# A change to a kernel

A Trainium2 kernel in Tile for eight cores. Each change is traced through the code before it is run; then its result is given, and at the end why.

## The inputs

From the reference program:

~~~python
D_MODEL = 1024
BATCH = 1
SEQ = 1024
DEPTH = 1
N_HEADS = 16
HEAD_DIM = 64
MIX_WIDTH = N_HEADS * HEAD_DIM
N_MIXERS = 2
SB_Q_BLOCK = 128
MOBA_BLOCK = 256
MOBA_TOPK = 3
MOBA_Q_CHUNK = 32
REL_BUCKETS = 32
REL_MAX_DIST = 128
LN_EPS = 1e-5
DEEPNORM_ALPHA = (2.0 * DEPTH) ** 0.25
DEEPNORM_BETA = (8.0 * DEPTH) ** -0.25
NEG_INF = -1e30
kernel_name = "hybrid_stickbreak_moba_deepnorm"
_drawn_inputs = setup_float32
def setup_float32(seed: int = 0) -> dict:
    key = jax.random.key(0)
    kx, kin, kout, kg, kb, kr = jax.random.split(key, 6)
    x = jax.random.normal(kx, (BATCH, SEQ, D_MODEL), jnp.float32)
    w_in = jax.random.normal(kin, (DEPTH, D_MODEL, 4 * MIX_WIDTH), jnp.float32) * D_MODEL ** -0.5
    w_out = (jax.random.normal(kout, (DEPTH, MIX_WIDTH, D_MODEL), jnp.float32)
             * MIX_WIDTH ** -0.5 * DEEPNORM_BETA)
    ln_g = 1.0 + 0.02 * jax.random.normal(kg, (DEPTH, D_MODEL), jnp.float32)
    ln_b = 0.02 * jax.random.normal(kb, (DEPTH, D_MODEL), jnp.float32)
    rel_table = 0.2 * jax.random.normal(kr, (REL_BUCKETS, N_HEADS), jnp.float32)
    return {"x": x, "w_in": w_in, "w_out": w_out, "ln_g": ln_g, "ln_b": ln_b,
            "rel_table": rel_table}
def setup_float32(seed=0):
    import zlib
    import numpy as np
    out = dict(_drawn_inputs(seed))
    spreads = {}
    factors = {}
    for name, (base, spread) in spreads.items():
        noise = np.random.default_rng([zlib.crc32(name.encode()), seed]).standard_normal(out[name].shape)
        drawn = base * np.exp(spread * noise) if base else spread * noise
        out[name] = __import__('jax').numpy.asarray(drawn.astype(out[name].dtype))
    for name, factor in factors.items():
        out[name] = (out[name] * factor).astype(out[name].dtype)
    return out
def setup_inputs():
    return {k: jnp.asarray(v).astype(jnp.bfloat16) for k, v in setup_float32(0).items()}
~~~

## The kernel

This version passes the check below.

~~~python
from contextlib import ExitStack
import concourse.bass as bass
import concourse.tile as tile
from concourse import mybir
from concourse.kernels.custom_comms.operand import DstId, remote_transfer
from concourse.libnrt import PhysicalAddress, logical_to_physical_core_id
from concourse.replica_groups import get_dma_mask_from_physical
F32 = mybir.dt.float32
BF = mybir.dt.bfloat16
AF = mybir.ActivationFunctionType
ALU = mybir.AluOpType
ET = mybir.EngineType
ALPHA = 2.0 ** 0.25
EPS = 1e-5
CORES = [list(range(8))]
GROUPS = [(256, 512), (0, 256), (768, 1024), (512, 768)]
def input_shard_spec():
    return {}
def kernel(tc, ins, outs):
    nc = tc.nc
    x, w_in, w_out = ins["x"], ins["w_in"], ins["w_out"]
    out = outs[0]
    PS = bass.MemoryType.PSUM
    NG = len(GROUPS)
    with ExitStack() as es:
        cp = es.enter_context(tc.tile_pool(name="const", bufs=1))
        wp = es.enter_context(tc.tile_pool(name="work", bufs=1))
        ep = es.enter_context(tc.tile_pool(name="wexp", bufs=7))
        pp = es.enter_context(tc.tile_pool(name="psum", bufs=1, space=PS))
        uid = [0]
        def bank(i, shape, dt, name):
            uid[0] += 1
            return pp.tile(shape, dt, name=f"{name}{uid[0]}", offset=2048 * i)
        es.enter_context(tc.manual_schedule(engines={ET.PE, ET.Activation, ET.Pool, ET.SP, ET.DVE}))
        ident = cp.tile([128, 128], BF, name="ident")
        negone = cp.tile([128, 128], BF, name="negone")
        negtri = cp.tile([128, 128], BF, name="negtri")
        ones1 = cp.tile([128, 128], BF, name="ones1")
        nhalf = cp.tile([128, 1], F32, name="nhalf")
        warm = cp.tile([128, 512], BF, name="warm")
        nc.vector.memset(warm[:], 0.0)
        nc.vector.memset(ones1[:], 1.0)
        nc.vector.memset(negone[:], -1.0)
        nc.vector.memset(nhalf[:], -0.5)
        nc.gpsimd.affine_select(out=ident[:], in_=ones1[:], pattern=[[1, 128]], base=0,
                                channel_multiplier=-1, compare_op=ALU.is_equal, fill=0.0)
        nc.gpsimd.affine_select(out=negtri[:], in_=negone[:], pattern=[[-1, 128]], base=0,
                                channel_multiplier=1, compare_op=ALU.is_ge, fill=0.0)
        big = cp.tile([128, 4, 128], BF, name="big")
        keep = cp.tile([128, 4, 128], BF, name="keep")
        nc.vector.memset(big[:], 1e30)
        nc.gpsimd.affine_select(out=keep[:], in_=big[:], pattern=[[0, 4], [1, 128]], base=0,
                                channel_multiplier=-1, compare_op=ALU.is_gt, fill=0.0)
        wps = bank(0, [128, 512], F32, "wps")
        for _ in range(5):
            nc.tensor.matmul(wps[:], lhsT=warm[:, :128], rhs=warm[:], start=True, stop=True)
        xs = wp.tile([128, 2, 1024], BF, name="xs")
        xo = wp.tile([96, 1024], BF, name="xo")
        w = wp.tile([128, 4, 8, 128], BF, name="w")
        wo = wp.tile([128, 8, 4, 258], BF, name="wo")
        wv = w_in[0].rearrange("(c p) (t e) -> t p c e", p=128, t=4)
        dma = nc.sync.dma_start
        for r in range(2):
            dma(out=xs[:, r, :], in_=x[0][128 * r:128 * r + 128])
        pid = nc.sync.partition_id()
        apid = nc.scalar.partition_id()
        for i, (eng, p) in enumerate(((nc.scalar, apid), (nc.scalar, apid), (nc.sync, pid))):
            eng.dma_start(out=xo[32 * i:32 * i + 32, :], in_=x[0][bass.ds(p * 32 + 256 * (i + 1), 32), :])
        def load_w(t, parts=1):
            n = 8 // parts
            for i in range(parts):
                dma(out=w[:, t, n * i:n * i + n], in_=wv[t][:, n * i:n * i + n, bass.ds(pid * 128, 128)])
        load_w(0, 2)
        load_w(1, 2)
        split = []
        for a, b in GROUPS:
            rows = (b - a) // 8
            split.append((rows, 128 // rows))
        tot = {}
        for rows, nq in sorted(set(split)):
            fold_id = cp.tile([128, rows], F32, name=f"fid{nq}")
            nc.vector.tensor_reduce(out=fold_id[:], in_=ident[:].rearrange("p (k r) -> p r k", k=nq),
                                    axis=mybir.AxisListType.X, op=ALU.add)
            tot[nq] = cp.tile([128, 128], F32, name=f"tot{nq}")
            for q in range(nq):
                nc.vector.tensor_scalar(tot[nq][:, rows * q:rows * (q + 1)], fold_id[:], 1.0 / 1024, None, ALU.mult)
        mine, ev, ob, og = [], [], [], []
        for (a, b), (rows, nq) in zip(GROUPS, split):
            mine.append(wp.tile([128, 8, rows], BF, name=f"mine{a}"))
            ev.append(wp.tile([128, 8, rows], BF, name=f"ev{a}"))
            ob.append(wp.tile([128, 1024 // nq], BF, name=f"ob{a}"))
            og.append(wp.tile([rows, 8, 1024], BF, name=f"og{a}"))
        out_sems = [[2 * g + 1] for g in range(NG)]
        for g in range(NG):
            out_sems[g].append(2 * NG + 3 + g)
        mx = wp.tile([128, 96, 8], BF, name="mx")
        xg = [wp.tile([128, 256, 8], BF, name=f"xg{i}") for i in range(3)]
        cc = es.enter_context(tc.collective(replica_groups=CORES, sems=3 * NG + 5,
                                            shared_outs=[t[:] for t in ev + og + xg]))
        xT = [wp.tile([128, 4, 256], BF, name=f"xT{i}") for i in range(2)]
        qT = wp.tile([128, 1024], BF, name="qT")
        kT = wp.tile([128, 1024], BF, name="kT")
        gT = wp.tile([128, 1024], F32, name="gT")
        V = wp.tile([128, 8, 128], BF, name="V")
        nacc, nz = [0], [0]
        acc_at = [4]
        deferred = []
        def flush(n=1):
            for _ in range(min(n, len(deferred))):
                deferred.pop(0)()
        def acc_tile(shape, name):
            nacc[0] += 1
            return bank(acc_at[0] + nacc[0] % 2, shape, F32, name)
        def transpose_rb(r, hf):
            cols = slice(128 * r, 128 * r + 128)
            pT = bank(4 + 2 * r + hf, [128, 4, 128], BF, "pT")
            for i in range(4):
                dc = 4 * hf + i
                nc.tensor.transpose(pT[:, i, :], xs[:, r, 128 * dc:128 * dc + 128], ident[:])
            (nc.vector.tensor_copy if hf == 0 else nc.scalar.copy)(xT[hf][:, :, cols], pT[:])
        def transpose_own():
            for hf in range(2):
                pT = bank(2 + hf, [128, 4, 96], BF, "pO")
                for i in range(4):
                    dc = 4 * hf + i
                    nc.tensor.transpose(pT[:, i, :], xo[:, 128 * dc:128 * dc + 128], ident[0:96, 0:96])
                (nc.vector.tensor_copy if hf == 0 else nc.scalar.copy)(
                    mx[:, :, 4 * hf:4 * hf + 4], pT[:].rearrange("p d r -> p r d"))
            incs = []
            for i in range(3):
                incs.append(cc.remote_dma_broadcast_einops(
                    xg[i][:].rearrange("p (r j) d -> p r (j d)", r=8),
                    mx[:, 32 * i:32 * i + 32, :].rearrange("p j d -> p (j d)"),
                    remote_sem=cc.sems[2 * NG + i], repeat="R p f -> S p R f"))
            for i in range(3):
                cc.wait_inc(cc.sems[2 * NG + i], incs[i], acquire=[xg[i][:]])
        def xcols(p, dc):
            return xT[dc // 4][:, dc % 4, :] if p == 0 else xg[p - 1][:, :, dc]
        def xblock(r, dc):
            p, o = r // 2, r % 2
            return xT[dc // 4][:, dc % 4, 128 * o:128 * o + 128] if p == 0 else xg[p - 1][:, 128 * o:128 * o + 128, dc]
        def proj_T(t, dst, scale, p):
            acc = acc_tile([128, 256], "acc")
            for dc in range(8):
                nc.tensor.matmul(acc[:], lhsT=w[:, t, dc, :], rhs=xcols(p, dc), start=dc == 0, stop=dc == 7)
            nc.vector.tensor_scalar(dst[:, 256 * p:256 * p + 256], acc[:], scale, None, ALU.mult)
            flush()
        def proj_V(p):
            acc = acc_tile([128, 2, 128], "accv")
            for i in range(2):
                for dc in range(8):
                    nc.tensor.matmul(acc[:, i, :], lhsT=xblock(2 * p + i, dc), rhs=w[:, 2, dc, :],
                                     start=dc == 0, stop=dc == 7)
            nc.vector.tensor_scalar(V[:, 2 * p:2 * p + 2, :], acc[:], 0.5, None, ALU.mult)
            flush()
        def proj_G(p):
            proj_T(3, gT, 1.0, p)
        def proj_QK(p):
            proj_T(0, qT, 0.125, p)
            proj_T(1, kT, 1.0, p)
        def span(c, kb):
            lo = max(128 * kb, 512 * c)
            return lo, 512 * (c + 1) - lo
        sp, fold = {}, {}
        def softplus_steps(c, slots, at=None):
            work = []
            for kbs in slots:
                zt = bank((0, 2, 6)[nz[0] % 3] if at is None else at, [128, 2, 512], F32, "zs")
                nz[0] += 1
                off = 0
                for kb in kbs:
                    lo, n = span(c, kb)
                    for h in range(2):
                        nc.tensor.matmul(zt[:, h, off:off + n], lhsT=kT[64 * h:64 * h + 64, 128 * kb:128 * kb + 128],
                                         rhs=qT[64 * h:64 * h + 64, lo:lo + n], start=off == 0, stop=True,
                                         skip_group_check=True)
                    off += n
                work.append((kbs, zt, off))
            for kbs, zt, cols in work:
                s = wp.tile([128, 2, cols], BF, name=f"sp{c}_{kbs[0]}")
                nc.scalar.activation(s[:], zt[:, :, :cols], AF.Softplus)
                folds, off = [], 0
                for kb in kbs:
                    n = span(c, kb)[1]
                    if kb >= 4 * c:
                        nc.gpsimd.affine_select(out=s[:, :, off:off + 128], in_=s[:, :, off:off + 128],
                                                pattern=[[0, 2], [1, 128]], base=0, channel_multiplier=-1,
                                                compare_op=ALU.is_gt, fill=0.0)
                    sp[c, kb] = (s, off)
                    if kb > 0:
                        folds.append((c, kb, s, off, n))
                    off += n
                if folds:
                    deferred.append(lambda folds=folds: [fold_step(*f) for f in folds])
        def fold_step(c, kb, s, off, n):
            t = wp.tile([128, n], BF, name=f"fold{c}_{kb}")
            cols = slice(off, off + n)
            nc.vector.tensor_tensor(t[0:64, :], s[0:64, 0, cols], s[64:128, 0, cols], ALU.add)
            nc.vector.tensor_tensor(t[64:128, :], s[64:128, 1, cols], s[0:64, 1, cols], ALU.add)
            if kb < 4 * c + 3:
                prev = fold[c, kb]
                pn = prev.shape[1]
                nc.vector.tensor_tensor(t[:, n - pn:], t[:, n - pn:], prev[:], ALU.add)
            fold[c, kb - 1] = t
        wsum = cp.tile([128, 8], F32, name="wsum")
        wsj = wp.tile([128, 4, 256], BF, name="wsj")
        def row_sum_act(R):
            nc.scalar.activation(wsj[:], wo[:, R, :, 0:256], AF.Copy, accum_out=wsum[:, R:R + 1])
        def row_sum_dve(R):
            nc.vector.tensor_scalar(wsj[:], wo[:, R, :, 0:256], 1.0, None, ALU.mult, ALU.add,
                                    accum_out=wsum[:, R:R + 1])
        def row_sums_pool(a, b):
            add = nc.gpsimd.tensor_tensor
            t = wp.tile([128, b - a, 256], F32, name="wst")
            add(t[:], wo[:, a:b, 0, 0:256], wo[:, a:b, 1, 0:256], ALU.add)
            add(t[:], t[:], wo[:, a:b, 2, 0:256], ALU.add)
            add(t[:], t[:], wo[:, a:b, 3, 0:256], ALU.add)
            n = 128
            while n > 1:
                add(t[:, :, 0:n], t[:, :, 0:n], t[:, :, n:2 * n], ALU.add)
                n //= 2
            add(wsum[:, a:b], t[:, :, 0], t[:, :, 1], ALU.add)
        def mean_columns():
            hl = cp.tile([128, 8, 2], BF, name="whl")
            nc.gpsimd.tensor_scalar(wsum[:], wsum[:], 1.0 / 1024, None, ALU.mult)
            nc.gpsimd.tensor_copy(hl[:, :, 0], wsum[:])
            nc.gpsimd.tensor_tensor(hl[:, :, 1], wsum[:], hl[:, :, 0], ALU.subtract)
            for q in range(4):
                nc.gpsimd.tensor_copy(wo[:, :, q, 256:258], hl[:])
        xmn = cp.tile([128, NG], F32, name="xmn")
        px = cp.tile([128, NG], F32, name="px")
        def residual_sums():
            for g in range(NG):
                nc.vector.tensor_reduce(out=px[:, g:g + 1], in_=xres[g][:], axis=mybir.AxisListType.X, op=ALU.add)
        def residual_means():
            pm = bank(0, [128, 512], F32, "pmx")
            nc.tensor.matmul(pm[:, 0:NG], lhsT=tot[4][:], rhs=px[:], start=True, stop=True)
            nc.vector.tensor_scalar(xmn[:], pm[:, 0:NG], -ALPHA, None, ALU.mult)
        transpose_rb(0, 0)
        transpose_rb(0, 1)
        transpose_rb(1, 0)
        transpose_own()
        transpose_rb(1, 1)
        proj_QK(0)
        nc.vector.tensor_copy(w[0:1, 2, 0, 0:1], qT[0:1, 0:1])
        load_w(2)
        load_w(3)
        for R in range(8):
            dma(out=wo[:, R, :, 0:256], in_=w_out[0][128 * R:128 * R + 128, :].rearrange("p (q f) -> p q f", q=4))
        xres = []
        for a, b in GROUPS:
            rows = (b - a) // 8
            nq = 128 // rows
            xr = wp.tile([128, 1024 // nq], BF, name=f"xr{a}")
            for q in range(nq):
                dma(out=xr[rows * q:rows * (q + 1), :],
                    in_=x[0][bass.ds(pid * rows + a, rows), 1024 // nq * q:1024 // nq * (q + 1)])
            xres.append(xr)
        lngb = {}
        for rows, nq in sorted(set(split)):
            f = 1024 // nq
            lg = cp.tile([128, f], BF, name=f"lg{nq}")
            lb = cp.tile([128, f], BF, name=f"lb{nq}")
            for t, src in ((lg, ins["ln_g"]), (lb, ins["ln_b"])):
                for q in range(nq):
                    dma(out=t[rows * q:rows * (q + 1), :], in_=src[0:1, f * q:f * (q + 1)].broadcast_to([rows, f]))
            lngb[nq] = (lg, lb)
        proj_QK(1)
        proj_T(0, qT, 0.125, 2)
        softplus_steps(0, [(3, 2), (1,), (0,)])
        proj_T(1, kT, 1.0, 2)
        proj_QK(3)
        proj_V(3)
        softplus_steps(1, [(7, 6), (5,), (4,)])
        row_sum_act(0)
        row_sum_act(1)
        row_sums_pool(2, 5)
        proj_V(2)
        proj_V(1)
        proj_G(3)
        softplus_steps(1, [(3,), (2,), (1,)])
        proj_G(2)
        proj_G(1)
        softplus_steps(1, [(0,)], at=0)
        gate = wp.tile([128, 1024], F32, name="gate")
        th = wp.tile([128, 1024], F32, name="th")
        def make_tanh(a, b):
            nc.scalar.activation(th[:, a:b], gT[:, a:b], AF.Tanh, scale=0.5)
        def slots(g):
            return [(g, kb) for kb in range(GROUPS[g][1] // 128 - 2, -1, -2)]
        def geometry(g, k0):
            a, b = GROUPS[g]
            res, off = [], 0
            for kb in (k0, k0 + 1):
                lo = max(128 * kb, a)
                res.append((kb, lo, b - lo, off))
                off += b - lo
            return res, off
        ne = [0]
        def logits(batch, hook=None):
            zs = []
            for g, k0 in batch:
                a, b = GROUPS[g]
                c = a // 512
                zt = bank((2, 6, 4)[ne[0] % 3], [128, 2, 512], F32, "ze")
                ne[0] += 1
                zs.append(zt)
                geo, cols = geometry(g, k0)
                for kb, lo, n, off in geo:
                    for h in range(2):
                        hp = slice(64 * h, 64 * h + 64)
                        nc.tensor.matmul(zt[:, h, off:off + n], lhsT=kT[hp, 128 * kb:128 * kb + 128],
                                         rhs=qT[hp, lo:lo + n], start=off == 0, stop=False, skip_group_check=True)
                for kb, lo, n, off in geo:
                    clo = max(lo, 128 * (kb + 1))
                    if clo < b:
                        ft = fold[c, kb]
                        co = clo - (512 * (c + 1) - ft.shape[1])
                        for h in range(2):
                            hp = slice(64 * h, 64 * h + 64)
                            nc.tensor.matmul(zt[:, h, off + clo - lo:off + n], lhsT=negone[hp, :],
                                             rhs=ft[hp, co:co + b - clo], start=False, stop=False,
                                             skip_group_check=True)
            res = []
            for (g, k0), zt in zip(batch, zs):
                a, b = GROUPS[g]
                c = a // 512
                geo, cols = geometry(g, k0)
                for kb, lo, n, off in geo:
                    st, so = sp[c, kb]
                    so += lo - span(c, kb)[0]
                    for h in range(2):
                        nc.tensor.matmul(zt[:, h, off:off + n], lhsT=negtri[:], rhs=st[:, h, so:so + n],
                                         start=False, stop=off > 0, skip_group_check=True)
                if hook is not None:
                    hook()
                wt = ep.tile([128, 2, 512], BF, name="wt", tag="wt")
                nc.scalar.activation(wt[:, :, :cols], zt[:, :, :cols], AF.Exp)
                res.append((g, k0, wt))
            return res
        oaccs = {}
        def masks(items):
            for g, k0, wt in items:
                if k0 * 128 >= GROUPS[g][0]:
                    for _, _, _, off in geometry(g, k0)[0]:
                        nc.vector.tensor_tensor(wt[:, :, off:off + 128], wt[:, :, off:off + 128], keep[:, 0:2, :],
                                                ALU.min)
        def make_gate(a, b):
            nc.vector.scalar_tensor_tensor(gate[:, a:b], th[:, a:b], 1.0, gT[:, a:b], ALU.add, ALU.mult)
        def av(items):
            for g, k0, wt in items:
                a, b = GROUPS[g]
                if g not in oaccs:
                    oaccs[g] = bank((0, 1, 0, 6)[g], [128, 256], F32, "oacc")
                oacc = oaccs[g]
                geo, _ = geometry(g, k0)
                for kb, lo, n, off in reversed(geo):
                    first = kb == b // 128 - 1
                    pieces = [(0, 128), (128, n - 128)] if kb * 128 >= a and not first else [(0, n)]
                    for po, m in pieces:
                        o = lo - a + po
                        for h in range(2):
                            nc.tensor.matmul(oacc[64 * h:64 * h + 64, o:o + m], lhsT=V[:, kb, 64 * h:64 * h + 64],
                                             rhs=wt[:, h, off + po:off + po + m], start=first, stop=kb == 0,
                                             skip_group_check=True)
                if k0 == 0:
                    send_rows(g, oacc)
        def send_rows(g, oacc):
            a, b = GROUPS[g]
            nc.vector.tensor_tensor(mine[g][:].rearrange("p s f -> p (s f)"), oacc[:, :b - a],
                                    gate[:, a:b], ALU.mult)
            inc = cc.remote_dma_broadcast_einops(ev[g][:], mine[g][:], remote_sem=cc.sems[2 * g],
                                                 rearrange="R p S f -> S p R f", local_sem=cc.sems[3 * NG + 3])
            cc.wait_inc(cc.sems[2 * g], inc, acquire=[ev[g][:]])
        ys, hs, sqs, pms, rss = {}, {}, {}, {}, {}
        def out_proj(g, bk, steps=range(8)):
            rows, nq = split[g]
            if g not in ys:
                ys[g] = bank(bk, [128, 512], F32, "y")[:, 0:258]
            for R in steps:
                for q in range(nq):
                    nc.tensor.matmul(ys[g][rows * q:rows * (q + 1), :], lhsT=ev[g][:, R, :],
                                     rhs=wo[:, R, q, :], start=R == 0, stop=R == 7,
                                     tile_position=(0, rows * q))
        def stats(g):
            a, b = GROUPS[g]
            rows, nq = split[g]
            f = 1024 // nq
            y = ys[g]
            nm = cp.tile([128, 1], F32, name=f"nm{a}")
            nj = cp.tile([128, 2], F32, name=f"nj{a}")
            nc.vector.tensor_scalar(nj[:], y[:, f:f + 2], -1.0, xmn[:, g:g + 1], ALU.mult, ALU.add, accum_out=nm[:])
            h = wp.tile([128, f], F32, name=f"h{a}")
            nc.vector.scalar_tensor_tensor(h[:], xres[g][:], ALPHA, y[:, 0:f], ALU.mult, ALU.add)
            sq = wp.tile([128, f], F32, name=f"sq{a}")
            ss = cp.tile([128, 1], F32, name=f"ss{a}")
            nc.scalar.activation(sq[:], h[:], AF.Square, bias=nm[:], accum_out=ss[:])
            hs[g], sqs[g] = (h, nm), ss
        def variance(g, bk):
            pms[g] = bank(bk, [128, 512], F32, "pm")[:, 0:1]
            nc.tensor.matmul(pms[g], lhsT=tot[split[g][1]][:], rhs=sqs[g][:], start=True, stop=True)
        def rstd(g):
            vv = cp.tile([128, 1], F32, name=f"vv{GROUPS[g][0]}")
            rs = cp.tile([128, 1], F32, name=f"rs{GROUPS[g][0]}")
            nc.vector.tensor_scalar(vv[:], pms[g], EPS, None, ALU.add)
            nc.gpsimd.tensor_tensor(rs[:], vv[:], nhalf[:], ALU.pow)
            rss[g] = rs
        def center(g):
            h, nm = hs[g]
            c = wp.tile([128, h.shape[1]], F32, name=f"hc{GROUPS[g][0]}")
            nc.vector.scalar_tensor_tensor(c[:], h[:], nm[:], lngb[split[g][1]][0][:], ALU.add, ALU.mult)
            hs[g] = c
        def final_scale(g):
            lb = lngb[split[g][1]][1]
            nc.vector.scalar_tensor_tensor(ob[g][:], hs[g][:], rss[g][:], lb[:], ALU.mult, ALU.add)
        def part(mask, q, n):
            bits = [i for i in range(16) if mask >> i & 1]
            return sum(1 << i for i in bits[q::n])
        nparts = {}
        def own_rows(g):
            rows, nq = split[g]
            f = 1024 // nq
            for q in range(nq):
                nc.scalar.copy(og[g][:, 0, f * q:f * (q + 1)], ob[g][rows * q:rows * (q + 1), :])
        def rows_out(g, npart=1, copied=False):
            (a, b), (rows, nq) = GROUPS[g], split[g]
            f = 1024 // nq
            n = nq // npart
            nparts[g] = npart, not copied
            for arm in tc.SwitchCoreId([ET.Pool, ET.SP]):
                me = arm.logical % 8
                phys = [logical_to_physical_core_id(arm.logical - me + r, arm.node_id_4) for r in range(8)]
                cores = [get_dma_mask_from_physical(p, phys[0]) for p in phys]
                dst = PhysicalAddress.from_phys(phys[0], node_id=arm.node_id_4)
                sems = [cc.sems[i] for i in out_sems[g]]
                for k in range(npart if me or not copied else 0):
                    cc.remote_dma_fused([
                        remote_transfer(dst_ids=[DstId(rid=dst.rid, pnc=dst.pnc)],
                                        dma_engine_mask=part(cores[me], q - n * k, n),
                                        remote_sem=sems[k].sem, src=ob[g][rows * q:rows * (q + 1), :],
                                        dst=og[g][:, me, f * q:f * (q + 1)])
                        for q in range(n * k, n * (k + 1))], local_sem=cc.sems[3 * NG + 4])
                if g == NG - 1:
                    cc.wait_inc(cc.sems[3 * NG + 3], NG * nc.gpsimd.remote_dma_broadcast_local_sem_inc,
                                acquire_for_writing=[t[:] for t in mine], block_collective=True)
                    sends = sum(n for n, own in nparts.values() if me or own)
                    if sends:
                        cc.wait_inc(cc.sems[3 * NG + 4], sends * cores[me].bit_count(),
                                    acquire_for_writing=[t[:] for t in ob], block_collective=True)
                if me == 0:
                    for k in range(npart):
                        cols = slice(f * n * k, f * n * (k + 1))
                        cc.wait_inc(sems[k], sum(m.bit_count() for m in cores[copied:]), acquire=[og[g][:, copied:, cols]])
                        ov = out[0, a:b, cols].rearrange("(r p) f -> p r f", p=rows)
                        dma(out=ov, in_=og[g][:, :, cols])
        A, B, C, D = [slots(g) for g in range(4)]
        w0 = logits(A + B)
        acc_at[0] = 0
        row_sum_dve(5)
        row_sum_dve(6)
        proj_G(0)
        proj_V(0)
        flush(8)
        masks(w0)
        residual_sums()
        make_tanh(0, 512)
        row_sum_act(7)
        mean_columns()
        w1 = logits(C[:3])
        make_gate(0, 512)
        av(w0)
        masks(w1)
        make_tanh(512, 1024)
        w2 = logits([C[3], D[0], D[1]])
        residual_means()
        make_gate(512, 1024)
        out_proj(0, 1)
        stats(0)
        w3 = logits(D[2:])
        variance(0, 1)
        rstd(0)
        out_proj(1, 4, range(4))
        masks(w2)
        center(0)
        av(w1)
        av(w2[:1])
        final_scale(0)
        rows_out(0)
        out_proj(1, 4, range(4, 8))
        stats(1)
        av(w2[1:])
        av(w3)
        center(1)
        out_proj(2, 5, range(3))
        variance(1, 4)
        rstd(1)
        out_proj(2, 5, range(3, 8))
        stats(2)
        final_scale(1)
        rows_out(1)
        out_proj(3, 7)
        variance(2, 2)
        rstd(2)
        center(2)
        stats(3)
        variance(3, 3)
        rstd(3)
        final_scale(2)
        own_rows(2)
        rows_out(2, 2, True)
        center(3)
        final_scale(3)
        own_rows(3)
        rows_out(3, 2, True)
~~~

## The check

Each version is built for the chip and then run in the instruction-level simulator with its race detector on. The run must end, and the outputs must be finite and agree with the reference within bounds. A version can fail by a data race, a semaphore race, a deadlock, NaN or inf, wrong values, a read of memory that it has not written, or a refusal by the build. The simulator fills memory that was never written with NaN and refuses most reads of bytes that still belong to an earlier tile. Tile gives a tile its slot at its first write; tiles of one tag take their slots in the order in which the code first writes them, while other ready work may be reordered; a deadlock over slots is found when the kernel is built.

## Change 1, to the kernel above

~~~diff
--- before.py
+++ after.py
@@ -36,12 +36,12 @@
         negone = cp.tile([128, 128], BF, name="negone")
         negtri = cp.tile([128, 128], BF, name="negtri")
         ones1 = cp.tile([128, 128], BF, name="ones1")
-        nhalf = cp.tile([128, 1], F32, name="nhalf")
+        eps = cp.tile([128, 1], F32, name="eps")
         warm = cp.tile([128, 512], BF, name="warm")
         nc.vector.memset(warm[:], 0.0)
         nc.vector.memset(ones1[:], 1.0)
         nc.vector.memset(negone[:], -1.0)
-        nc.vector.memset(nhalf[:], -0.5)
+        nc.vector.memset(eps[:], EPS)
         nc.gpsimd.affine_select(out=ident[:], in_=ones1[:], pattern=[[1, 128]], base=0,
                                 channel_multiplier=-1, compare_op=ALU.is_equal, fill=0.0)
         nc.gpsimd.affine_select(out=negtri[:], in_=negone[:], pattern=[[-1, 128]], base=0,
@@ -399,12 +399,9 @@
         def variance(g, bk):
             pms[g] = bank(bk, [128, 512], F32, "pm")[:, 0:1]
             nc.tensor.matmul(pms[g], lhsT=tot[split[g][1]][:], rhs=sqs[g][:], start=True, stop=True)
-        def rstd(g):
-            vv = cp.tile([128, 1], F32, name=f"vv{GROUPS[g][0]}")
-            rs = cp.tile([128, 1], F32, name=f"rs{GROUPS[g][0]}")
-            nc.vector.tensor_scalar(vv[:], pms[g], EPS, None, ALU.add)
-            nc.gpsimd.tensor_tensor(rs[:], vv[:], nhalf[:], ALU.pow)
-            rss[g] = rs
+        def deviation(g):
+            rss[g] = cp.tile([128, 1], F32, name=f"sd{GROUPS[g][0]}")
+            nc.scalar.activation(rss[g][:], pms[g], AF.Sqrt, bias=eps[:])
         def center(g):
             h, nm = hs[g]
             c = wp.tile([128, h.shape[1]], F32, name=f"hc{GROUPS[g][0]}")
@@ -412,6 +409,7 @@
             hs[g] = c
         def final_scale(g):
             lb = lngb[split[g][1]][1]
+            nc.vector.reciprocal(rss[g][:], rss[g][:])
             nc.vector.scalar_tensor_tensor(ob[g][:], hs[g][:], rss[g][:], lb[:], ALU.mult, ALU.add)
         def part(mask, q, n):
             bits = [i for i in range(16) if mask >> i & 1]
@@ -478,7 +476,7 @@
         stats(0)
         w3 = logits(D[2:])
         variance(0, 1)
-        rstd(0)
+        deviation(0)
         out_proj(1, 4, range(4))
         masks(w2)
         center(0)
@@ -493,22 +491,22 @@
         center(1)
         out_proj(2, 5, range(3))
         variance(1, 4)
-        rstd(1)
+        deviation(1)
         out_proj(2, 5, range(3, 8))
+        final_scale(1)
+        rows_out(1, 2)
         stats(2)
-        final_scale(1)
-        rows_out(1)
+        center(2)
         out_proj(3, 7)
         variance(2, 2)
-        rstd(2)
-        center(2)
+        deviation(2)
         stats(3)
+        final_scale(2)
+        rows_out(2, 2, True)
         variance(3, 3)
-        rstd(3)
-        final_scale(2)
+        deviation(3)
+        center(3)
         own_rows(2)
-        rows_out(2, 2, True)
-        center(3)
         final_scale(3)
         own_rows(3)
         rows_out(3, 2, True)
~~~

### Trace

1. The diff, hunk by hunk.
   - Constants: `nhalf` [128,1] F32 set to -0.5 becomes `eps` [128,1] F32 set to `EPS`.
   - `rstd(g)` (DVE add, then Pool `pow`, tiles `vv` and `rs`) becomes `deviation(g)`: one ScalarE `AF.Sqrt` from PSUM `pms[g]`, bias `eps[:]`, into the F32 tile `sd{a}`.
   - `final_scale` gains an in-place DVE `reciprocal` on `rss[g]`.
   - The first call becomes `deviation(0)`.
   - The tail: `deviation(1)`; `final_scale(1)` moves before `stats(2)`; `rows_out(1)` becomes `rows_out(1, 2)`; `center(2)` moves before `out_proj(3, 7)`; `final_scale(2)` and `rows_out(2, 2, True)` move before `variance(3, 3)`; `center(3)` moves before `own_rows(2)`, which stays where it was.

2. Is the new arithmetic equal to the old? `tot` carries 1/1024, so `pms[g]` is the variance. The old form gives (var + EPS)^-0.5. The new form gives sqrt(1·var + EPS), then its reciprocal. The Trainium skill's ScalarE page gives `func(scale * in + bias)`, and it recommends the Sqrt-then-VectorE-reciprocal pairing. The measured sqrt error of 58 ULP in fp32 is negligible before a bf16 output. Values agree.

3. Are the operands legal? ScalarE may read PSUM. `pms[g]` is [128,1] F32, and `eps` is a [128,1] SBUF bias written by the `memset` at the top before any use. `reciprocal` runs SBUF to SBUF on DVE. No `nhalf`, `vv` or `rs` reference remains: `rstd` was the only reader, and its four calls are replaced by `deviation(0)` to `deviation(3)`. Closed.

4. Does `final_scale` read the deviation where it needs the inverse? Each g is scaled once, so the in-place reciprocal is applied once. The scalar operand `rss[g][:]` is written by DVE and read by the next DVE instruction, a hazard that needs a semaphore. Both accesses go through the same tile, so the dependency is visible and Tile emits the wait. Closed.

5. PSUM banks in the new order. `variance(1, 4)` reuses bank 4 after `stats(1)` has read `ys[1]`. `ys[2]` sits in bank 5, `ys[3]` in bank 7, `pms[2]` in bank 2 and `pms[3]` in bank 3. `deviation(g)` follows its `variance(g)` each time. The reader of `pms` moves from DVE to ACT on the same tile, so it is still tracked. No bank assignment changed. Closed.

6. Definitions before use in the tail. `final_scale(1)` needs `center(1)` (earlier) and `deviation(1)` (just before). `center(2)` needs `hs[2]` from `stats(2)`, directly above it with `rows_out` before that. `final_scale(2)` needs `center(2)` and `deviation(2)`: both precede. `center(3)` needs `stats(3)`: precedes. `final_scale(3)` needs `deviation(3)`: precedes. All hold.

7. `rows_out(1, 2)`: do the semaphores and counts fit? All groups have 256 rows, so rows = 32 and nq = 4; npart 2 gives n = 2. `out_sems[1]` is [3, 2·4+3+1] = [3, 12], within `sems=3 * NG + 5` = 17.
   - The users of index 12 are only group 1. xg uses 8 to 10, groups 0 to 3 have seconds 11 to 14, and 15 and 16 are the local ones.
   - For k = 0, q = 0, 1 the parts are bits[0::2] and bits[1::2]; for k = 1, q − 2 gives 0 and 1 again. Each fused send covers the whole mask of the core, so each `sems[k]` receives one full bit count per sender.
   - The wait is `sum(... for m in cores[0:])`, eight senders, because `copied` is False and core 0 also sends. It matches.
   - At g = 3, `sends` is the sum of npart: group 0 gives 1, group 1 now 2, groups 2 and 3 give 2 each, so 7 on the other cores. On core 0 only entries with `own` True count: 1 + 2 = 3. Core 0 issues 1 + 2 + 0 + 0 = 3. It matches.

8. Does core 0 have group 2's own rows before it stores them? With `copied=True`, the send loop is `range(npart if me or not copied else 0)`, so core 0 sends nothing to itself. The remote writes go to `og[g][:, me, ...]` with me = 1 to 7. The wait acquires `og[g][:, copied:, cols]`, that is slots 1 to 7 only. Slot 0 of `og[2]` has one writer, `own_rows(2)`: `nc.scalar.copy(og[g][:, 0, f * q:f * (q + 1)], ob[g][rows * q:rows * (q + 1), :])`.

9. Where is that writer now? The new sequence is `final_scale(2)`, `rows_out(2, 2, True)`, `variance(3, 3)`, `deviation(3)`, `center(3)`, `own_rows(2)`. The store is inside `rows_out`: `dma(out=ov, in_=og[g][:, :, cols])`, whose source is all eight slots.
   - k = 0: cols = 0 to 511, `og[2][0:32, 0:8, 0:512]`, slot 0 included, never written.
   - k = 1: cols = 512 to 1023, slot 0 again never written.
   Could some earlier write fill slot 0? `og` tiles are created by `wp.tile` and listed in `shared_outs`; no memset touches them. Group 2's tile is distinct by name (`og768`), so groups 0 and 1 do not fill it.

10. Could the store still come after the copies by dependency? Tile derives dependencies from program order, so the later ACT copy becomes a write after the DMA's read: it waits for the store and cannot feed it. SP is also under `manual_schedule`, so SP's own printed order stands. The read is therefore of unwritten bytes on every schedule, on core 0, for output rows 768 to 799. This is an ordered access, so a race is not the first form. The simulator has NaN there, which the store would carry to `out`.

11. Group 3 by comparison: `own_rows(3)` precedes `rows_out(3, 2, True)`, so its slot 0 is written. Can core 0 hang in the group 2 wait? Its wait counts only cores 1 to 7, which send from `ob[2]` after `final_scale(2)`; nothing there needs core 0's later work. No cycle appears.

12. Weighing: the arithmetic, counts and banks close. The certain fault is the group 2 store reading `og[2][:, 0, :]` ahead of `own_rows(2)`. The forecast is a failure by a read of never-written memory, with NaN in the output as the nearest alternative form of the same fault.

Verdict before the run: it reads memory that it has not written, or goes out of bounds (chance of passing: 3 in 100).

### Result

The version read memory that it had not written, or went out of bounds.

~~~text
concourse.bass_interp.WorkerFailure: Worker process crashed during simulation: 1 (exit code 1)
Worker 1 raised RuntimeError: Attempt to read data for sbuf tensor og768_165 (id: 31) accessed memory that's partially uninitialized
~~~

## Trying a fix

Step 9 found this: `og768` in the message is `og[2]`, and its uninitialized part is slot 0, rows 768 to 799, which the store reads before `own_rows(2)`. The copy must precede `rows_out(2, 2, True)` and follow `final_scale(2)`. Step 11 clears group 3.

~~~diff
--- before.py
+++ after.py
@@ -503,9 +503,9 @@
         stats(3)
         final_scale(2)
+        own_rows(2)
         rows_out(2, 2, True)
         variance(3, 3)
         deviation(3)
         center(3)
-        own_rows(2)
         final_scale(3)
         own_rows(3)
~~~

With the copies first, slots 1 to 7 come from the waited sends and slot 0 from ScalarE, so the store reads only written bytes. The copy still follows `final_scale(2)` on the same `ob[2]`. No tile, bank or semaphore is added. What remains is a fault hidden so far: the split send of group 1 on index 12, or `Sqrt` and the reciprocal. Their counts (3 and 7 sends) and values agree when recounted, so a pass is likely. Chance of passing: 91 in 100.

The patched version passed the check.

The run confirms that the group 2 store now has written bytes in all eight slots, and that the rest of change 1 passes this check; the patched version was not run on a chip. The patch cures the fault and keeps the early `rows_out(2, 2, True)`. It gives up the late place of the four ScalarE copies: with printed order kept, `deviation(3)` now queues behind them.

## Why change 1 failed

This `wait_inc`, without `block_collective=True`, orders this core's later accesses to the buffers in its `acquire=`, here slots 1 to 7. Tile orders the rest of the store's source by program order, so slot 0 needs its local writer first. The first kernel had that order: `own_rows(2)` stood directly before `rows_out(2, 2, True)`. By the code, a chip (not run) would be harmed: it would store leftover bytes to output rows 768 to 799.

The trace in hindsight. The forecast was right. Steps 8 and 9 decided it, and both hold. One sentence of step 2 is false: for `Rsqrt` the skill's ScalarE page advises VectorE's reciprocal followed by a Sqrt, not Sqrt followed by the reciprocal. Both orders give the same value in exact arithmetic, so the forecast did not turn on it. Recounted: 17 semaphores, seconds 11 to 14, local sends 7 on the other cores and 3 on core 0, seven senders for group 2. The result settles that the simulator stops at the store's read, so the NaN that step 10 says the store would carry did not need to reach `out`.

To carry over. When a change moves a store whose wait acquires only part of its source tile, or moves a local writer of that tile, check that the local writer of the remaining part still comes before the store in program order.
